# Gate and beta projection in the input-projection phase: column-tiled fp32 matmuls read straight from the raw weight tile, with the semaphore hand-offs around them

A Trainium2 kernel in raw Bass, reviewed for correctness before it was run.

## The reference

~~~python
import jax, jax.numpy as jnp
from jax import lax
import numpy as np
D_MODEL = 1024
BATCH = 1
SEQ = 2048
DEPTH = 1
GRID_W = 64
CTX_LEN = 256
MIX_W = D_MODEL
HEAD_DIM = 64
GDN_W = MIX_W // 2
HGRN_W = MIX_W - GDN_W
GDN_HEADS = GDN_W // HEAD_DIM
HGRN_HEADS = HGRN_W // HEAD_DIM
CONV_W = 3
CHUNK = 64
D_FF = 4 * D_MODEL
N_MOD = 6
EPS = 1e-6
LB_FLOOR = 1e-30
IN_SIZES = (3 * GDN_W, GDN_W, 4 * GDN_HEADS, HGRN_W, HGRN_W, HGRN_W, HGRN_W, HGRN_W)
N_IN = 4 * GDN_W + 4 * GDN_HEADS + 5 * HGRN_W
kernel_name = 'hybrid_gdn_hgrn2_prefix_dit'
def rms_norm(x, g):
    xf = x.astype(jnp.float32)
    y = xf * lax.rsqrt(jnp.mean(xf * xf, axis=-1, keepdims=True) + EPS)
    return (y * g.astype(jnp.float32)).astype(x.dtype)
def head_rms(o, g):
    return o * lax.rsqrt(jnp.mean(o * o, axis=-1, keepdims=True) + EPS) * g.astype(jnp.float32)
def modulate(h, shift, scale):
    return h * (1 + scale) + shift
def split_proj(p):
    idx, acc = [], 0
    for s in IN_SIZES[:-1]:
        acc += s
        idx.append(acc)
    return jnp.split(p, idx, axis=-1)
def heads(z, n_heads):
    b, t, _ = z.shape
    return z.reshape(b, t, n_heads, -1).transpose(0, 2, 1, 3)
def merge_heads(z):
    b, h, t, d = z.shape
    return z.transpose(0, 2, 1, 3).reshape(b, t, h * d)
def flip_t(z):
    return jnp.flip(z, axis=2)
def to_col_major(z):
    b, l, ch = z.shape
    rows = l // GRID_W
    return z.reshape(b, rows, GRID_W, ch).transpose(0, 2, 1, 3).reshape(b, l, ch)
def from_col_major(z):
    b, l, ch = z.shape
    rows = l // GRID_W
    return z.reshape(b, GRID_W, rows, ch).transpose(0, 2, 1, 3).reshape(b, l, ch)
def short_conv(z, w):
    return lax.conv_general_dilated(
        z, w[:, None, :], window_strides=(1,), padding=((CONV_W // 2, CONV_W // 2),),
        dimension_numbers=('NWC', 'WIO', 'NWC'), feature_group_count=z.shape[-1])
def l2norm(z):
    return z * lax.rsqrt(jnp.sum(z * z, axis=-1, keepdims=True) + EPS)
def masked_exp(diff, mask):
    return jnp.where(mask, jnp.exp(jnp.where(mask, diff, 0.0)), 0.0)
def gated_delta_chunked(q, k, v, log_g, beta, s0):
    b, h, t, dk = q.shape
    dv = v.shape[-1]
    n = t // CHUNK
    rs = lambda z: z.reshape(b, h, n, CHUNK, *z.shape[3:])
    q, k, v, log_g, beta = rs(q), rs(k), rs(v), rs(log_g), rs(beta)
    gam = jnp.cumsum(log_g, axis=-1)
    incl = jnp.tril(jnp.ones((CHUNK, CHUNK), bool))
    strict = jnp.tril(jnp.ones((CHUNK, CHUNK), bool), -1)
    diff = gam[..., :, None] - gam[..., None, :]
    dec_incl = masked_exp(diff, incl)
    dec_strict = jnp.where(strict, dec_incl, 0.0)
    kb = k * beta[..., None]
    m = jnp.einsum('bhnid,bhnjd->bhnij', kb, k) * dec_strict
    a = m + jnp.eye(CHUNK, dtype=q.dtype)
    u = lax.linalg.triangular_solve(a, v * beta[..., None], left_side=True, lower=True, unit_diagonal=True)
    w = lax.linalg.triangular_solve(a, kb * jnp.exp(gam)[..., None], left_side=True, lower=True, unit_diagonal=True)
    qk = jnp.einsum('bhnid,bhnjd->bhnij', q, k) * dec_incl
    q_dec = q * jnp.exp(gam)[..., None]
    k_dec = k * jnp.exp(gam[..., -1:] - gam)[..., None]
    g_last = jnp.exp(gam[..., -1])
    def step(s, xs):
        u_c, w_c, qk_c, qd_c, kd_c, gl_c = xs
        v_new = u_c - jnp.einsum('bhck,bhkv->bhcv', w_c, s)
        o = jnp.einsum('bhck,bhkv->bhcv', qd_c, s) + jnp.einsum('bhij,bhjv->bhiv', qk_c, v_new)
        s = gl_c[..., None, None] * s + jnp.einsum('bhck,bhcv->bhkv', kd_c, v_new)
        return s, o
    xs = tuple(jnp.moveaxis(z, 2, 0) for z in (u, w, qk, q_dec, k_dec, g_last))
    s_fin, o = lax.scan(step, s0, xs)
    return jnp.moveaxis(o, 0, 2).reshape(b, h, t, dv), s_fin
def hgrn2_chunked(q, k, v, log_f, s0):
    b, h, t, dk = q.shape
    dv = v.shape[-1]
    n = t // CHUNK
    rs = lambda z: z.reshape(b, h, n, CHUNK, *z.shape[3:])
    q, k, v, log_f = rs(q), rs(k), rs(v), rs(log_f)
    bc = jnp.cumsum(log_f, axis=3)
    q_dec = q * jnp.exp(bc)
    k_dec = k * jnp.exp(bc[..., -1:, :] - bc)
    f_last = jnp.exp(bc[..., -1, :])
    incl = jnp.tril(jnp.ones((CHUNK, CHUNK), bool))[..., None]
    def step(s, xs):
        q_c, k_c, v_c, b_c, qd_c, kd_c, fl_c = xs
        diff = b_c[:, :, :, None, :] - b_c[:, :, None, :, :]
        dec = masked_exp(diff, incl)
        a = jnp.einsum('bhid,bhjd,bhijd->bhij', q_c, k_c, dec)
        o = jnp.einsum('bhck,bhkv->bhcv', qd_c, s) + jnp.einsum('bhij,bhjv->bhiv', a, v_c)
        s = fl_c[..., None] * s + jnp.einsum('bhck,bhcv->bhkv', kd_c, v_c)
        return s, o
    xs = tuple(jnp.moveaxis(z, 2, 0) for z in (q, k, v, bc, q_dec, k_dec, f_last))
    s_fin, o = lax.scan(step, s0, xs)
    return jnp.moveaxis(o, 0, 2).reshape(b, h, t, dv), s_fin
def two_way(scan_fn, ctx_f, ctx_b, lat_f, lat_b, s0):
    oc_f, sc_f = scan_fn(*ctx_f, s0)
    oc_b, sc_b = scan_fn(*tuple(flip_t(z) for z in ctx_b), s0)
    ol_f, _ = scan_fn(*lat_f, sc_f)
    ol_b, _ = scan_fn(*tuple(flip_t(z) for z in lat_b), sc_b)
    return oc_f + flip_t(oc_b), ol_f + flip_t(ol_b)
def gdn_inputs(qkv, ab, conv_w, a_log, dt_bias):
    qkv = jax.nn.silu(short_conv(qkv.astype(jnp.float32), conv_w.astype(jnp.float32)))
    q, k, v = jnp.split(qkv, 3, axis=-1)
    q = l2norm(heads(q, GDN_HEADS)) * HEAD_DIM ** -0.5
    k = l2norm(heads(k, GDN_HEADS))
    v = heads(v, GDN_HEADS)
    b, t, _ = ab.shape
    ab = ab.astype(jnp.float32).reshape(b, t, 4, GDN_HEADS)
    log_g = -jnp.exp(a_log.astype(jnp.float32)) * jax.nn.softplus(ab[:, :, 0:2] + dt_bias.astype(jnp.float32))
    beta = jax.nn.sigmoid(ab[:, :, 2:4])
    return q, k, v, log_g.transpose(2, 0, 3, 1), beta.transpose(2, 0, 3, 1)
def hgrn_inputs(q, f_f, f_b, i, lb):
    q = heads(jax.nn.silu(q.astype(jnp.float32)), HGRN_HEADS) * HEAD_DIM ** -0.5
    v = heads(i.astype(jnp.float32), HGRN_HEADS)
    ks, lfs = [], []
    for d, fz in enumerate((f_f, f_b)):
        z = heads(fz.astype(jnp.float32), HGRN_HEADS)
        lbd = lb[d].astype(jnp.float32).reshape(HGRN_HEADS, 1, HEAD_DIM)
        log_lb = jnp.log(jnp.maximum(lbd, LB_FLOOR))
        lfs.append(jnp.logaddexp(log_lb, jnp.log1p(-lbd) + jax.nn.log_sigmoid(z)))
        ks.append((1 - lbd) * jax.nn.sigmoid(-z))
    return q, v, ks, lfs
def mixer(h_ctx, h_lat, w_in, conv_w, a_log, dt_bias, gdn_g, hgrn_g, lb, w_out, need_ctx):
    dt = h_lat.dtype
    b = h_lat.shape[0]
    pc = split_proj(h_ctx @ w_in)
    pl = split_proj(h_lat @ w_in)
    qc, kc, vc, gc, bc = gdn_inputs(pc[0], pc[2], conv_w, a_log, dt_bias)
    ql, kl, vl, gl, bl = gdn_inputs(pl[0], pl[2], conv_w, a_log, dt_bias)
    s0a = jnp.zeros((b, GDN_HEADS, HEAD_DIM, HEAD_DIM), jnp.float32)
    oa_c, oa_l = two_way(gated_delta_chunked,
                         (qc, kc, vc, gc[0], bc[0]), (qc, kc, vc, gc[1], bc[1]),
                         (ql, kl, vl, gl[0], bl[0]), (ql, kl, vl, gl[1], bl[1]), s0a)
    hq_c, hv_c, hk_c, hf_c = hgrn_inputs(pc[3], pc[4], pc[5], pc[6], lb)
    hq_l, hv_l, hk_l, hf_l = hgrn_inputs(*tuple(to_col_major(z) for z in pl[3:7]), lb)
    s0b = jnp.zeros((b, HGRN_HEADS, HEAD_DIM, HEAD_DIM), jnp.float32)
    ob_c, ob_l = two_way(hgrn2_chunked,
                         (hq_c, hk_c[0], hv_c, hf_c[0]), (hq_c, hk_c[1], hv_c, hf_c[1]),
                         (hq_l, hk_l[0], hv_l, hf_l[0]), (hq_l, hk_l[1], hv_l, hf_l[1]), s0b)
    def merge(oa, ob, ga, gb, col_major):
        ya = merge_heads(head_rms(oa, gdn_g)) * jax.nn.silu(ga.astype(jnp.float32))
        yb = merge_heads(head_rms(ob, hgrn_g))
        if col_major:
            yb = from_col_major(yb)
        yb = yb * jax.nn.sigmoid(gb.astype(jnp.float32))
        return jnp.concatenate([ya, yb], axis=-1).astype(dt) @ w_out
    y_lat = merge(oa_l, ob_l, pl[1], pl[7], True)
    y_ctx = merge(oa_c, ob_c, pc[1], pc[7], False) if need_ctx else None
    return y_ctx, y_lat
def sq_relu_mlp(h, w1, w2):
    return jnp.square(jax.nn.relu(h @ w1)) @ w2
def setup_inputs(seed: int = 0) -> dict:
    key = jax.random.key(seed)
    ks = jax.random.split(key, 20)
    nrm = lambda k, shape, s: jax.random.normal(k, shape, jnp.float32) * s
    x = nrm(ks[0], (BATCH, SEQ, D_MODEL), 1.0)
    c = nrm(ks[1], (BATCH, D_MODEL), 1.0)
    ctx = nrm(ks[2], (BATCH, CTX_LEN, D_MODEL), 1.0)
    c_ctx = nrm(ks[3], (D_MODEL,), 1.0)
    w_mod = nrm(ks[4], (DEPTH, D_MODEL, N_MOD * D_MODEL), D_MODEL ** -0.5)
    b_mod = nrm(ks[5], (DEPTH, N_MOD * D_MODEL), 0.02)
    norm1_g = 1.0 + nrm(ks[6], (DEPTH, D_MODEL), 0.05)
    norm2_g = 1.0 + nrm(ks[7], (DEPTH, D_MODEL), 0.05)
    w_in = nrm(ks[8], (DEPTH, D_MODEL, N_IN), D_MODEL ** -0.5)
    conv_w = nrm(ks[9], (DEPTH, CONV_W, 3 * GDN_W), CONV_W ** -0.5)
    a_log = jnp.log(jax.random.uniform(ks[10], (DEPTH, 2, GDN_HEADS), jnp.float32, 1.0, 16.0))
    dt_bias = jnp.log(jnp.expm1(jax.random.uniform(ks[11], (DEPTH, 2, GDN_HEADS), jnp.float32, 1e-3, 1e-1)))
    gdn_norm_g = 1.0 + nrm(ks[12], (DEPTH, HEAD_DIM), 0.05)
    hgrn_norm_g = 1.0 + nrm(ks[13], (DEPTH, HEAD_DIM), 0.05)
    lb_logits = nrm(ks[14], (DEPTH, 2, HGRN_W), 0.5)
    w_out = nrm(ks[15], (DEPTH, MIX_W, D_MODEL), MIX_W ** -0.5)
    w_mlp1 = nrm(ks[16], (DEPTH, D_MODEL, D_FF), D_MODEL ** -0.5)
    w_mlp2 = nrm(ks[17], (DEPTH, D_FF, D_MODEL), D_FF ** -0.5)
    final_g = 1.0 + nrm(ks[18], (D_MODEL,), 0.05)
    return {'x': x, 'c': c, 'ctx': ctx, 'c_ctx': c_ctx, 'w_mod': w_mod, 'b_mod': b_mod,
            'norm1_g': norm1_g, 'norm2_g': norm2_g, 'w_in': w_in, 'conv_w': conv_w,
            'a_log': a_log, 'dt_bias': dt_bias, 'gdn_norm_g': gdn_norm_g, 'hgrn_norm_g': hgrn_norm_g,
            'lb_logits': lb_logits, 'w_out': w_out, 'w_mlp1': w_mlp1, 'w_mlp2': w_mlp2, 'final_g': final_g}
def reference(x, c, ctx, c_ctx, w_mod, b_mod, norm1_g, norm2_g, w_in, conv_w, a_log, dt_bias,
              gdn_norm_g, hgrn_norm_g, lb_logits, w_out, w_mlp1, w_mlp2, final_g):
    p = jax.nn.softmax(lb_logits.astype(jnp.float32), axis=0)
    lower_bounds = jnp.maximum(jnp.cumsum(p, axis=0) - p[0:1], 0.0)
    sc_lat = jax.nn.silu(c)
    sc_ctx = jax.nn.silu(c_ctx)
    x_lat, x_ctx = x, ctx
    for l in range(DEPTH):
        need_ctx = l < DEPTH - 1
        m_lat = jnp.split((sc_lat @ w_mod[l] + b_mod[l])[:, None, :], N_MOD, axis=-1)
        m_ctx = jnp.split(sc_ctx @ w_mod[l] + b_mod[l], N_MOD, axis=-1)
        h_lat = modulate(rms_norm(x_lat, norm1_g[l]), m_lat[0], m_lat[1])
        h_ctx = modulate(rms_norm(x_ctx, norm1_g[l]), m_ctx[0], m_ctx[1])
        y_ctx, y_lat = mixer(h_ctx, h_lat, w_in[l], conv_w[l], a_log[l], dt_bias[l],
                             gdn_norm_g[l], hgrn_norm_g[l], lower_bounds[l], w_out[l], need_ctx)
        x_lat = x_lat + m_lat[2] * y_lat
        h_lat = modulate(rms_norm(x_lat, norm2_g[l]), m_lat[3], m_lat[4])
        x_lat = x_lat + m_lat[5] * sq_relu_mlp(h_lat, w_mlp1[l], w_mlp2[l])
        if need_ctx:
            x_ctx = x_ctx + m_ctx[2] * y_ctx
            h_ctx = modulate(rms_norm(x_ctx, norm2_g[l]), m_ctx[3], m_ctx[4])
            x_ctx = x_ctx + m_ctx[5] * sq_relu_mlp(h_ctx, w_mlp1[l], w_mlp2[l])
    return rms_norm(x_lat, final_g)
_drawn_inputs = setup_inputs
def setup_inputs(seed=0):
    import zlib
    import numpy as np
    out = dict(_drawn_inputs(seed))
    spreads = {}
    factors = {'ctx': 6.992, 'c_ctx': 5.646, 'gdn_norm_g': 3.738, 'hgrn_norm_g': 4.815}
    for name, (base, spread) in spreads.items():
        noise = np.random.default_rng([zlib.crc32(name.encode()), seed]).standard_normal(out[name].shape)
        drawn = base * np.exp(spread * noise) if base else spread * noise
        out[name] = __import__('jax').numpy.asarray(drawn.astype(out[name].dtype))
    for name, factor in factors.items():
        out[name] = (out[name] * factor).astype(out[name].dtype)
    return out
~~~

## The kernel before

This version passed the check below.

Parts that the change does not touch are left out, as marked.

~~~python
from contextlib import ExitStack
import numpy as np
import concourse.bass as bass
from concourse import mybir
from concourse.alu_op_type import AluOpType as ALU
F32 = mybir.dt.float32
F32R = mybir.dt.float32r
I32 = mybir.dt.int32
ACT = mybir.ActivationFunctionType
AX_X = mybir.AxisListType.X
ds = bass.ds
P = 128
D = 1024
KT = D // P
SEQ, CTX = 2048, 256
TOK = CTX + SEQ
HD = 64
HEADS = 8
PAIRS = HEADS // 2
GRID_W = 64
ROWS = SEQ // GRID_W
CH = 64
NCH = TOK // CH
CCH = CTX // CH
SPOS = CTX + SEQ + CTX
C2 = 128
NL2, NC2 = SEQ // C2, CTX // C2
FF = 4 * D
FT = FF // P
TB = 512
NB = SEQ // TB
EPS = 1e-6
LB_FLOOR = 1e-30
V_BMOD, V_G1, V_G2, V_GF, V_CONV, V_LB, V_GDN, V_HGRN, V_END = 0, 48, 56, 64, 72, 108, 116, 117, 118
K_ID, K_ONE, K_BD = 0, 1, 2
K_INCL, K_EYE, K_L1T, K_LV, K_SEL, K_LAST = 3, 4, 5, 6, 16, 18
K_PAIR = 20
K_PICK = K_PAIR + 7
K_SPREAD = K_PICK + 1
NW_SUM = SEQ // P
K_END = K_SPREAD + NW_SUM
# ... lines 42 to 75 left out
def phase_front(nc, e):
    RING, UR = 12, 3
    BLOCKS = [(2, 8, M_XSHIFT)] + [(4, 0, M_SHIFT1)] * NB
    T0 = [0, 2, 6, 10, 14]
    NT = 18
    with nc.cleanup_on_exit(), ExitStack() as ctx:
        def sb(n, s, dt=F32):
            return ctx.enter_context(nc.sbuf_tensor(n, s, dt))
        def sem(n):
            return nc.alloc_semaphore(name="n_" + n)
# ... lines 86 to 93 left out
        mp = ctx.enter_context(nc.psum_tensor("n_mp", [P, 4, 512], F32))
        pt = ctx.enter_context(nc.psum_tensor("n_pt", [P, 3, 512], F32))
        cc = ctx.enter_context(nc.psum_tensor("n_cc", [P, 512], F32))
        C_SC, C_MOD = V_END, V_END + 16
# ... lines 98 to 119 left out
        with nc.Block() as block:
            @block.sync
            def _(sp):
# ... lines 123 to 145 left out
                sp.dma_start(e.p_raw[:, 0, :, 0:AB_W], e.w_in[0].rearrange("(k p) n -> p k n", p=P)[:, :, AB_COL:AB_COL + AB_W]
                             ).then_inc(e.p_w_in[0], 16)
                sp.dma_start(e.p_raw[:, 1], e.w_in[0].rearrange("(k p) n -> p k n", p=P)[:, :, 0:P]).then_inc(e.p_w_in[1], 16)
                load_x(3)
                load_x(4)
# ... lines 151 to 273 left out
            def _(dve):
# ... lines 275 to 279 left out
                lg = e.cols[:, V_LB:V_LB + 8]
                dve.tensor_tensor(tmp[:, :], lg, lg, ALU.subtract).then_inc(chain, 1)
                dve.wait_ge(lbe, 1)
                dve.reciprocal(tmp[:, :], tmp2[:, :]).then_inc(chain, 1)
                dve.wait_ge(chain, 2)
                dve.tensor_tensor(tmp[:, :], tmp[:, :], tmp2[:, :], ALU.mult).then_inc(chain, 1)
                dve.wait_ge(chain, 3)
                dve.tensor_tensor(tmp[:, :], tmp[:, :], tmp[:, :], ALU.subtract).then_inc(chain, 1)
                dve.wait_ge(chain, 4)
                dve.tensor_scalar(e.lbf[:, :], tmp[:, :], 0.0, LB_FLOOR, ALU.max, ALU.max)
# ... lines 290 to 326 left out
                def low(b, k):
# ... lines 328 to 331 left out
                    dve.scalar_tensor_tensor(e.h_lo[b][:, k, :], ur[:, g % UR, 0:n], e.mod[:, s0 + k:s0 + k + 1],
                                             e.h_hi[b][:, k, :].bitcast(F32), ALU.add, ALU.subtract).then_inc(lo_ready, 1)
                inverse(0)
                square(1)
# ... lines 336 to 360 left out
KINDS = [("q", 0, True), ("k", 512, True), ("v", 1024, True), ("ga", 1536, False),
         ("hq", 2080, False), ("hff", 2592, True), ("hfb", 3104, True), ("hv", 3616, True), ("gb", 4128, False)]
AB_COL, AB_W = 2048, 4 * HEADS
TILES = 4
PW = TOK + 4
def phase_project(nc, e):
    with ExitStack() as ctx:
        def sb(n, s, dt=F32):
            return ctx.enter_context(nc.sbuf_tensor(n, s, dt))
        def sem(n):
            return ctx.enter_context(nc.semaphore(n))
        raw = e.p_raw
        whi = sb("p_whi", [P, 2, KT, P], F32R)
        wlo = sb("p_wlo", [P, 2, KT, P], F32R)
        yrow = [sb("p_y%d" % u, [P, TOK]) for u in range(2)]
        srow = sb("p_s", [P, TOK])
        rt = sb("p_rt", [P, 2, TB])
        par = sb("p_par", [P, 4])
        pg = ctx.enter_context(nc.psum_tensor("p_pg", [P, 5, 512], F32))
        pn = ctx.enter_context(nc.psum_tensor("p_pn", [P, 3, 512], F32))
        mw, macc = sb("p_mw", [P, 2, TB]), sb("p_macc", [P, TB])
        w_in = e.p_w_in
        mw_in = [sem("p_mw_in0"), sem("p_mw_in1")]
        m_part, m_acc, m_sums = sem("p_m_part"), sem("p_m_acc"), sem("p_m_sums")
        w_hi, w_lo = sem("p_w_hi"), sem("p_w_lo")
        group_full, group_free = sem("p_full"), sem("p_free")
        par_ready, begun, conv_a = sem("p_par_ready"), sem("p_begun"), sem("p_conv_a")
        y_ready = [sem("p_yr%d" % u) for u in range(2)]
        y_out = [sem("p_yout%d" % u) for u in range(2)]
        act_y, sq_ready, ss_done, root_ready, inv_ready, mul_done = (
            sem("p_acty"), sem("p_sq"), sem("p_ss"), sem("p_root"), sem("p_inv"), sem("p_mul"))
        ab_out = sem("p_ab_out")
        ab_a, ab_d = sem("p_ab_a"), sem("p_ab_d")
        win = e.w_in[0].rearrange("(k p) n -> p k n", p=P)
        wmod = e.w_mod[0].rearrange("(k p) n -> p k n", p=P)
        MC = 8
        modps = pg[:, 0, 480:512]
        def blocks_of(has_ctx):
            out = [(0, CTX, 0, 1, None)] if has_ctx else []
            return out + [(b + 1, TB, CTX + TB * b, CTX + 2 + TB * b, b) for b in range(NB)]
        FULL = blocks_of(True)
        QKV, QK = 3 * TILES, 2 * TILES
        pgf = pg[:, :, :].rearrange("p b t -> p (b t)")
        AL = TB + CTX // 4
        ab_y, ab_g, ab_m, ab_c = (yrow[1][:, x * AL:(x + 1) * AL] for x in range(4))
        def group_no(m, j):
            return 5 + 5 * m + j + 1
# ... lines 408 to 413 left out
        def walk(one_kind):
            b = Count()
            b.tile, b.group, b.out, b.ready, b.acty, b.par, b.mul = 1 + QKV, 5 + 5 * QKV, 64 * QKV // 2, QKV // 2, 5 * QKV, 0, 5 * QK
            for kind, col, has in KINDS[3:]:
                one_kind(kind, col, has, b)
                n = len(blocks_of(has))
                b.tile += TILES
                b.group += n * TILES
                b.out += 16 * TILES // 2 * {"hff": 4, "hfb": 4}.get(kind, 1)
                b.ready += TILES // 2
# ... lines 424 to 431 left out
                s = e.sga if kind == "ga" else e.sgb
                return [(s[ds(t, 1), :, :], yrow[u][:, 0:SEQ])]
            if kind == "hq":
                return [(e.shq[ds(t, 1), :, :], yrow[u][:, 0:SEQ])]
            if kind == "hv":
                return [(e.shv[ds(t, 1), :, :], yrow[u][:, :])]
            d = 0 if kind == "hff" else 1
            out = []
            for s, row in ((e.shf, yrow[u]), (e.shk, srow)):
                for h in range(2):
                    out.append((s[ds(t * 2 + h, 1), d * HD:(d + 1) * HD, :], row[h * HD:(h + 1) * HD, :]))
            return out
        with nc.Block() as block:
            @block.sync
            def _(sp):
                sp.wait_ge(w_lo, 1)
                sp.dma_start(raw[:, 0], win[:, :, P:2 * P]).then_inc(w_in[0], 16)
                def load(m):
                    sp.wait_ge(w_lo, m + 2)
                    sp.dma_start(raw[:, (m + 1) % 2], win[:, :, (m + 2) * P:(m + 3) * P]).then_inc(w_in[(m + 1) % 2], 16)
                def store_ab(dst, rows, src, d):
                    dst = dst.rearrange("c h t -> h c t")
                    for q in range(4):
                        r = src[32 * q + rows:32 * q + rows + HEADS, :].rearrange("h (c t) -> h c t", t=CH)
                        n = TB // CH
                        at = q if d == 0 else NCH + q
                        sp.dma_start(dst[:, CCH + n * q:CCH + n * (q + 1)], r[:, 0:n]).then_inc(ab_out, 16)
                        sp.dma_start(dst[:, at:at + 1], r[:, n:n + 1]).then_inc(ab_out, 16)
                load(0)
                sp.wait_ge(ab_a, 5)
                for d in range(2):
# ... lines 463 to 467 left out
                def store(m):
# ... lines 469 to 471 left out
                    for h in range(2):
                        d = e.skqv[t % 2 * HD:(t % 2 + 1) * HD, :, t // 2 * 2 + (1, 0, 2)[k] * PAIRS + h, :]
                        r = y[h * HD:(h + 1) * HD, :].rearrange("p (c t) -> p c t", t=CH)
                        sp.dma_start(d[:, 0:NCH, :], r).then_inc(y_out[m % 2], 16)
                        sp.dma_start(d[:, NCH:NCH + CCH, :], r[:, 0:CCH]).then_inc(y_out[m % 2], 16)
# ... lines 477 to 481 left out
                def one_kind(kind, col, has, b):
                    with sp.Fori(0, TILES // 2) as i:
                        for u in range(2):
                            step = {"ga": 2 * P + AB_W, "gb": 0}.get(kind, 2 * P)
                            nxt = i * step + (col + (u + 2) * P) if step else col + (u + 2) * P
                            src = win[:, :, ds(nxt, P)]
                            sp.wait_ge(w_lo, i * 2 + (b.tile + u + 1))
                            q = (b.tile + u) % 2
                            sp.dma_start(raw[:, q], src).then_inc(w_in[q], 16)
                            sp.wait_ge(y_ready[u], i + (b.ready + 1))
                            for dst, src in dst_of(kind, i, u):
                                sp.dma_start(dst.rearrange("o p t -> (o p) t"), src).then_inc(y_out[u], 16)
                last = walk(one_kind)
                for u in range(2):
                    sp.wait_ge(y_out[u], last.out)
                sp.wait_ge(w_in[0], 16 * 20)
                sp.wait_ge(w_in[1], 16 * 19)
            @block.tensor
            def _(pe):
                def group(q, blk, m):
                    bank, n, _, _, _ = blk
                    for k in range(KT):
                        for j, (w, h) in enumerate(((whi, e.h_hi), (whi, e.h_lo), (wlo, e.h_hi))):
                            last = nc.tensor.matmul(pg[0:m, bank, 0:n], w[:, q, k, 0:m], h[bank][:, k, :],
                                                    start=(k == 0 and j == 0), stop=(k == KT - 1 and j == 2))
                    last.then_inc(group_full, 1)
                pe.wait_ge(w_lo, 1)
                for blk in blocks_of(True):
                    group(0, blk, P)
                def sums(m, j):
                    s = 5 * m + j
                    pe.wait_ge(sq_ready, s + 1)
                    if s >= 3:
                        pe.wait_ge(root_ready, s - 2)
                    _, w, at, _, _ = FULL[j]
                    nc.tensor.matmul(pn[:, s % 3, 0:w], e.onebd, srow[:, at:at + w], start=True, stop=True).then_inc(ss_done, 1)
                def mod_sums(c, released):
                    pe.wait_ge(m_acc, c + 1)
                    pe.wait_ge(group_free, released)
                    for s in range(TB // P):
                        last = nc.tensor.matmul(modps[:, c * 4 + s:c * 4 + s + 1], macc[:, s * P:(s + 1) * P],
                                                e.ones[:, 0:1], start=True, stop=True)
                    last.then_inc(m_sums, 1)
                for m in range(QKV):
                    pe.wait_ge(w_lo, m + 2)
                    for j, blk in enumerate(FULL):
                        pe.wait_ge(group_free, bank_read(m - 1, j) if m else j + 1)
                        group((m + 1) % 2, blk, P)
                        if j == 0 and 1 <= m <= QK:
                            sums(m - 1, 3)
# ... lines 532 to 541 left out
                def one_kind(kind, col, has, b):
# ... lines 543 to 545 left out
                    with pe.Fori(0, TILES // 2) as i:
                        for u in range(2):
                            pe.wait_ge(w_lo, i * 2 + (b.tile + u + 1))
                            for j, blk in enumerate(bl):
                                pe.wait_ge(group_free, i * (2 * n) + (b.group + u * n + j - n + 1 + (late if j < 3 else 0)))
                                group((b.tile + u) % 2, blk, P)
                    c = [kd[0] for kd in KINDS].index(kind)
# ... lines 553 to 575 left out
                        pool.wait_ge(m_part, done + 1)
                        nc.gpsimd.tensor_tensor(macc[:, :], macc[:, :], w, ALU.add).then_inc(m_part, 1)
                        done += 2
                    pool.wait_ge(m_part, done)
                    if k == KT - 1:
                        pool.sem_inc(m_acc, 1)
                    if x + 2 < MC * KT:
                        load(x + 2)
            @block.scalar
            def _(act):
                def split(q, n_in, groups, m=P):
                    act.wait_ge(w_in[q], n_in)
                    if groups is not None:
                        act.wait_ge(group_full, groups)
                    nc.scalar.activation(whi[:, q, :, 0:m], raw[:, q, :, 0:m], ACT.Copy).then_inc(w_hi, 1)
                act.wait_ge(w_in[0], 16)
                nc.scalar.activation(whi[:, 0].rearrange("p k (q r) -> p k q r", q=4),
                                     raw[:, 0, :, 0:AB_W].unsqueeze(2).to_broadcast([P, KT, 4, AB_W]), ACT.Copy).then_inc(w_hi, 1)
                split(1, 16, None)
                for j, (bank, _, _, _, lat) in enumerate(FULL):
                    act.wait_ge(group_full, j + 1)
                    for q in (range(4) if lat is None else (lat,)):
                        r = slice(32 * q, 32 * q + 32)
                        src = pg[r, bank, CH * q:CH * (q + 1)] if lat is None else pg[r, bank, :]
                        to = slice(TB, AL) if lat is None else slice(0, TB)
                        nc.scalar.activation(ab_g[r, to], src, ACT.Identity, bias=e.dtb[r, :])
                        last = nc.scalar.activation(ab_y[r, to], src, ACT.Sigmoid)
                    last.then_inc(group_free, 1)
                act.wait_ge(group_free, 5)
                act.sem_inc(ab_a, 5)
                z = ab_m
                nc.scalar.activation(z, ab_g, ACT.Abs).then_inc(ab_a, 1)
                act.wait_ge(ab_a, 6)
# ... lines 609 to 611 left out
                def begin(m, j):
                    bank, w, at, _, _ = FULL[j]
                    act.wait_ge(group_full, group_no(m, j))
                    if j == 0:
                        if m == 1:
                            act.wait_ge(ab_out, 16 * 32)
                        elif m:
                            act.wait_ge(y_out[m % 2], 64 * (m // 2))
                    nc.scalar.activation(yrow[m % 2][:, at:at + w], pg[:, bank, 0:w], ACT.Copy, scale=tap(m, 1)).then_inc(begun, 1)
                def silu(m, j):
                    _, w, at, _, _ = FULL[j]
# ... lines 623 to 664 left out
                def one_kind(kind, col, has, b):
                    bl = blocks_of(has)
                    n = len(bl)
                    with act.Fori(0, TILES // 2) as i:
                        for u in range(2):
# ... lines 670 to 672 left out
                            def full(j):
                                act.wait_ge(group_full, i * (2 * n) + (b.group + u * n + j + 1))
                            for j, (bank, w, at, _, lat) in enumerate(bl):
                                full(j)
# ... lines 677 to 693 left out
                                last = nc.scalar.activation(put(yrow[u]), src, f)
                                if kind in ("hff", "hfb"):
                                    last = nc.scalar.activation(put(srow), src, ACT.Sigmoid, scale=-1.0)
                                last.then_inc(group_free, 1)
                            act.wait_ge(group_free, i * (2 * n) + (b.group + (u + 1) * n))
                            act.sem_inc(act_y, n)
                            if kind in ("ga", "hv", "gb"):
                                act.sem_inc(y_ready[u], 1)
                walk(one_kind)
            @block.vector
            def _(dve):
                def split(q, n, m=P):
                    dve.wait_ge(w_hi, n)
                    dve.tensor_tensor(wlo[:, q, :, 0:m], raw[:, q, :, 0:m], whi[:, q, :, 0:m].bitcast(F32),
                                      ALU.subtract).then_inc(w_lo, 1)
                dve.wait_ge(w_hi, 1)
                dve.tensor_tensor(wlo[:, 0].rearrange("p k (q r) -> p k q r", q=4),
                                  raw[:, 0, :, 0:AB_W].unsqueeze(2).to_broadcast([P, KT, 4, AB_W]),
                                  whi[:, 0].bitcast(F32).rearrange("p k (q r) -> p k q r", q=4), ALU.subtract).then_inc(w_lo, 1)
                split(1, 2)
                g, m = ab_g, ab_m
                dve.wait_ge(ab_a, 6)
                dve.tensor_scalar(g, g, 0.0, None, ALU.max).then_inc(ab_d, 1)
                dve.wait_ge(ab_d, 1)
                dve.wait_ge(ab_a, 8)
                dve.tensor_tensor(g, g, m, ALU.add).then_inc(ab_d, 1)
                dve.wait_ge(ab_d, 2)
                dve.tensor_scalar(g, g, e.nexpa[:, :], None, ALU.mult).then_inc(ab_d, 1)
                dve.wait_ge(ab_d, 3)
                dve.memset(m, 1.0).then_inc(ab_d, 1)
                dve.wait_ge(ab_d, 4)
                dve.memset(m[:, 0:AL:CH], 0.0).then_inc(ab_d, 1)
                dve.wait_ge(ab_d, 5)
                dve.tensor_tensor_scan(ab_c, m, g, 0.0, ALU.mult, ALU.add).then_inc(ab_d, 1)
                dve.wait_ge(ab_d, 6)
                dve.memset(m[:, 0:AL:CH], 1.0).then_inc(ab_d, 1)
                dve.memset(m[:, CH - 1:AL:CH], 0.0).then_inc(ab_d, 1)
                dve.wait_ge(ab_d, 8)
                dve.tensor_tensor_scan(g[:, ::-1], m[:, ::-1], g[:, ::-1], 0.0, ALU.mult, ALU.add).then_inc(ab_d, 1)
# ... lines 733 to 798 left out
HB = HEADS // 2
Q_GAM, Q_CN, Q_BETA, Q_KDEC, Q_EG, Q_EGO, Q_REST = range(7)
# ... lines 801 to 835 left out
def phase_gdn(nc, e):
    with nc.cleanup_on_exit(), ExitStack() as ctx:
        def sb(n, s, dt=F32):
            return ctx.enter_context(nc.sbuf_tensor(n, s, dt))
        def sem(n):
            return nc.alloc_semaphore(name=n)
        W = [2, PAIRS, CH]
# ... lines 843 to 855 left out
        pa, pc, pb, pd = (ctx.enter_context(nc.psum_tensor("g_p" + n, [P, 2, *W], F32)) for n in "acbd")
# ... lines 857 to 881 left out
        def sources_first(t):
            return t.rearrange("p g (k b) t -> p k g b t", k=2)
        def steps(eng, first, body):
            first()
            body(None, 0, True, False, True)
# ... lines 887 to 904 left out
        with nc.Block() as block:
            @block.sync
            def _(sp):
                prime(sp, o_out)
                def load_rows(i, n):
                    for g in range(2):
                        v = e.sgam[g][ds(chunks(i, n)[g], 1)].rearrange("c (a h) t -> h c a t", h=2)
                        for h in range(2):
                            sp.dma_start(grow[h * HD:(h + 1) * HD, g:g + 1],
                                         v[h].unsqueeze(0).to_broadcast([HD, 1, PAIRS, CH])).then_inc(grow_in, 16)
                def load_kqa(i, n):
                    for g in range(2):
# ... lines 917 to 1264 left out
            def _(pool):
                def gaps(i, n):
# ... lines 1267 to 1270 left out
                    if i is not None or n:
                        pool.wait_ge(exp_ready, at(i, n, 1, 0))
                    nc.gpsimd.tensor_tensor(dd[:, :, :, :], grow[:, :, :, :], col(cola[:, Q_GAM]), ALU.subtract).then_inc(d_ready, 1)
                def seeds(i, n):
                    nc.gpsimd.tensor_tensor(c2[:, :, :, :], wide(K_EYE), col(cola[:, Q_BETA]), ALU.mult).then_inc(c_ready, 1)
# ... lines 1276 to 1320 left out
            def _(dve):
# ... lines 1322 to 1361 left out
                def body(i, n, a, c, pre):
# ... lines 1363 to 1392 left out
                    def residual_end():
                        dve.wait_ge(z_half, at(i, m, 1, 1))
                        dve.wait_ge(kv_turned, at(i, m, 1, 1))
                        dve.tensor_tensor(heads_first(z), heads_first(z), pb[:, :, 1], ALU.subtract).then_inc(z_ready, 1)
                    def carried():
                        dve.wait_ge(qs_done, at(i, m, 1, 1))
# ... lines 1399 to 1454 left out
def phase_hgrn_context(nc, e):
    with ExitStack() as ctx:
        def sb(n, s, dt=F32):
            return ctx.enter_context(nc.sbuf_tensor(n, s, dt))
        def sem(n):
            return ctx.enter_context(nc.semaphore(n))
        k, v = e.c_rows["k"], e.c_rows["v"]
        kt, vt = sb("c_kt", [P, NC2 * HEADS, P]), sb("c_vt", [P, NC2 * PAIRS, P])
        ps = ctx.enter_context(nc.psum_tensor("c_ps", [P, 8, 512], F32))
# ... lines 1464 to 1505 left out
def phase_hgrn_chunks(nc, e):
    with nc.cleanup_on_exit(), ExitStack() as ctx:
        def sb(n, s, dt=F32):
            return ctx.enter_context(nc.sbuf_tensor(n, s, dt))
        def sem(n):
            return nc.alloc_semaphore(name=n)
# ... lines 1512 to 1517 left out
        W = [HEADS, C2]
        NP = NL2 // 2
        NA = L2 - 1
# ... lines 1521 to 1527 left out
        pf, pb = (ctx.enter_context(nc.psum_tensor(f"b_p{n}", [P, 2, HEADS, HD], F32)) for n in "fb")
        px = ctx.enter_context(nc.psum_tensor("b_px", [P, 2, HEADS, HD], F32))
        py = ctx.enter_context(nc.psum_tensor("b_py", [P, PAIRS, C2], F32))
# ... lines 1531 to 1542 left out
        def got(i, j, per):
            return (j // 2 + 1) * per if i is None else i * per + (j // 2 + 1) * per
        def half(t, l, which):
            return t.rearrange("p h (b w s) -> p h b w s", w=2, s=1 << l)[:, :, :, which, :]
        def blocks(g, p, l):
# ... lines 1548 to 1552 left out
        def factor(g, p, l, which):
            v = blocks(g, p, l).rearrange("p h (b w) -> p h b w", w=2)[:, :, :, which]
            return v.unsqueeze(3).to_broadcast([P, HEADS, C2 >> l + 1, 1 << l])
        def steps(eng, first, body):
            first()
            body(None, 0, True, False, True)
# ... lines 1559 to 1578 left out
        with nc.Block() as block:
# ... lines 1580 to 1825 left out
            def _(act):
# ... lines 1827 to 1837 left out
                def level(g, i, m, l):
                    p = m % 2
                    act.wait_ge(k_up[g], at(i, m, L2, l + 1))
                    nc.scalar.activation(half(km[g][p][hi], l, 1), half(ks[g][p][hi, :, ::-1], l, 1), ACT.Copy).then_inc(km_up[g], 1)
                    if l == L2 - 1:
                        act.wait_ge(level_done[g], at(i, m, L2, L2))
# ... lines 1844 to 2007 left out
def phase_hgrn_states(nc, e):
    NS = NC2 + NL2
    with ExitStack() as ctx:
        def sb(n, s, dt=F32):
            return ctx.enter_context(nc.sbuf_tensor("s_" + n, s, dt))
        def sem(n):
            return ctx.enter_context(nc.semaphore("s_" + n))
        st = sb("st", [P, 4, NL2, HD])
        o, sq = sb("o", [P, 2, SEQ]), sb("sq", [P, SEQ])
        R = 2 * NW_SUM
        rt, gs = sb("rt", [R, 2, P]), sb("gs", [P, 1 + NL2, HEADS])
        yb, gb = sb("yb", [P, 2, SEQ]), sb("gb", [P, 2, SEQ])
        ps = ctx.enter_context(nc.psum_tensor("s_ps", [P, SEQ], F32))
        pn = ctx.enter_context(nc.psum_tensor("s_pn", [R, P], F32))
        bc = ctx.enter_context(nc.psum_tensor("s_bc", [P, 3, TB], F32))
# ... lines 2023 to 2200 left out
def phase_recurrences(nc, e):
    with ExitStack() as ctx:
        e.delta = ctx.enter_context(nc.sbuf_tensor("h_delta", [P, NC2 + NL2, HEADS, HD], F32))
        e.gtot = ctx.enter_context(nc.sbuf_tensor("h_gtot", [P, NC2 + NL2, HEADS], F32))
        e.oi = ctx.enter_context(nc.sbuf_tensor("h_oi", [P, PAIRS, SEQ], F32))
# ... lines 2206 to 2209 left out
        e.c_in = {n: ctx.enter_context(nc.semaphore("c_in_" + n)) for n in "fkv"}
        e.c_ones, e.c_scanned, e.c_decayed = (ctx.enter_context(nc.semaphore("c_" + n)) for n in ("ones", "scanned", "decayed"))
        with ExitStack() as first:
            e.b_rows = {n: [first.enter_context(nc.sbuf_tensor(f"b_{n}{g}0", [P, PAIRS if n == "v" else HEADS, C2], F32))
                            for g in range(2)] for n in "fkqv"}
            e.b_in = {n: [first.enter_context(nc.semaphore(f"b_{n}_in{g}0")) for g in range(2)] for n in "fkqv"}
# ... lines 2216 to 2218 left out
        e.s_stored = [e.kept.enter_context(nc.semaphore("s_st%d" % i)) for i in range(2)]
        e.y_stored = [e.kept.enter_context(nc.semaphore("y_st%d" % i)) for i in range(2)]
        e.y_load = [e.kept.enter_context(nc.semaphore("y_load%d" % i)) for i in range(2)]
        phase_hgrn_states(nc, e)
UPB = 4
PLAIN = {0: (0, 0), 2: (1, 0), 3: (0, 1), 5: (1, 1)}
MIXED = {4: 0, 1: 1, 6: 2}
PRE_AT = [75 + 12 * t for t in range(7)] + [171 + 13 * t for t in range(8)] + [281]
PRE_PIECES = {3: (0, 1), 4: (2,), 5: (3, 4), 6: (5, 6), 7: (7,)}
PRE_STORE = 9
T_HIGH = (2, 3, 4, 5, 6, 7, 8)
T_LOW = (3, 4, 5, 6, 8, 9, 10)
LATE_PREP = {3: (0, 1), 4: (2, 3), 5: (4, 5), 6: (6,)}
def join_operands(eng, t, done, count):
    b11, t2, b21, t3, b12, t4, b22 = (t(q) for q in range(7))
    eng.tensor_tensor(t3, b22, b12, ALU.subtract).then_inc(done, 1)
    eng.wait_ge(done, count + 1)
    eng.tensor_tensor(b12, b12, b11, ALU.subtract).then_inc(done, 1)
    eng.tensor_tensor(t2, t3, b11, ALU.add).then_inc(done, 1)
    eng.wait_ge(done, count + 3)
    eng.tensor_tensor(t4, b21, t2, ALU.subtract).then_inc(done, 1)
    return count + 4
def join_piece(eng, t, k, done, base):
    b11, t2, b21, t3, b12, t4, b22 = (t(q) for q in range(7))
    if k == 0:
        eng.tensor_tensor(t3, b22, b12, ALU.subtract).then_inc(done, 1)
    if k == 1:
        eng.wait_ge(done, base + 1)
        eng.tensor_tensor(b12, b12, b11, ALU.subtract).then_inc(done, 1)
    if k == 2:
        eng.wait_ge(done, base + 1)
        eng.tensor_tensor(t2, t3, b11, ALU.add).then_inc(done, 1)
    if k == 3:
        eng.wait_ge(done, base + 3)
        eng.tensor_tensor(t4, b21, t2, ALU.subtract).then_inc(done, 1)
def quadrants(w, kk):
    return w.rearrange("(h k p) (n c) -> k p n h c", h=2, p=P, n=2)[kk]
def phase_merge(nc, e):
    G = TB // CH
    with ExitStack() as ctx:
        def sb(n, s, dt=F32):
            return ctx.enter_context(nc.sbuf_tensor(n, s, dt))
        def sem(n):
            return ctx.enter_context(nc.semaphore(n))
# ... lines 2263 to 2270 left out
        pt = ctx.enter_context(nc.psum_tensor("y_pt", [P, 2, PAIRS, TB], F32))
# ... lines 2272 to 2282 left out
        with nc.Block() as block:
# ... lines 2284 to 2329 left out
            def _(act):
# ... lines 2331 to 2351 left out
                act.dma_start(e.o_gate[:, :].rearrange("p (k d) -> p k d", k=KT),
                              e.sgate[0:KT, :].unsqueeze(0).to_broadcast([P, KT, P])).then_inc(gate_in, 16)
                square(1)
                roots(1)
# ... lines 2356 to 2384 left out
            def _(dve):
# ... lines 2386 to 2394 left out
                def w_low(kk):
                    dve.wait_ge(wo_hi, kk + 1)
                    dve.tensor_tensor(t_lo[:, :, kk, :], lo32[:, :, kk, :], t_hi[:, :, kk, :].bitcast(F32), ALU.subtract).then_inc(wo_lo, 1)
                def add(b):
                    p = b % 2
# ... lines 2400 to 2436 left out
def phase_out(nc, e):
    FC = FF // D
    with ExitStack() as ctx:
        def sb(n, s, dt=F32):
            return ctx.enter_context(nc.sbuf_tensor("o_" + n, s, dt))
        def sem(n):
            return ctx.enter_context(nc.semaphore("o_" + n))
# ... lines 2444 to 2452 left out
        bank = ctx.enter_context(nc.psum_tensor("o_pg", [P, 4, TB], F32))
        pt = ctx.enter_context(nc.psum_tensor("o_pt", [P, 4, TB], F32))
        BX, BY, BV, BZ = range(4)
        BANK = (BX, BY, BX, BY, BV, BZ, BV)
# ... lines 2457 to 2471 left out
        N = M2 + FC * NW
        SETS = [0, M1, M1 + N1 // 2] + [M2 + NW * c for c in range(FC)]
        LAST_OF = {at - 1: k for k, at in enumerate(SETS) if k}
# ... lines 2475 to 2518 left out
        with nc.Block() as block:
            @block.sync
            def _(sp):
# ... lines 2522 to 2601 left out
                sp.dma_start(gate[:, :].rearrange("p (k d) -> p k d", k=KT),
                             e.sgate[3 * KT:4 * KT, :].unsqueeze(0).to_broadcast([P, KT, P])).then_inc(g2_in, 16)
                for i in range(N + 2):
                    last, first = i in LAST_OF, i - 1 in LAST_OF
                    for q in range(7):
# ... lines 2607 to 2633 left out
                        if q == 5 and i == M2 + 3:
                            sp.wait_ge(pre_gated, 64)
                            sp.dma_start(gate[:, :], e.final_g.unsqueeze(0).to_broadcast([P, D])).then_inc(gf_in, 16)
                for k in range(3):
                    sp.wait_ge(xm_out[k], 16 * len(range(k, N - M2, 3)))
            @block.gpsimd
            def _(pool):
                def mix_start(i):
# ... lines 2642 to 2647 left out
                    pool.wait_ge(mixed, 4 * i + 1)
                    nc.gpsimd.tensor_tensor(mix[:, 1], mix[:, 0], a11, ALU.subtract).then_inc(mixed, 1)
                def mix_turn(i):
                    nc.gpsimd.tensor_tensor(operand(i, 3), operand(i, 0), operand(i, 3), ALU.subtract).then_inc(mixed, 1)
                def mix_end(i):
                    if i:
                        pool.wait_ge(s_lo_ready, 7 * i)
                    pool.wait_ge(mixed, 4 * i + 2)
                    nc.gpsimd.tensor_tensor(mix[:, 2], operand(i, 2), mix[:, 1], ALU.subtract).then_inc(mixed, 1)
                def x_add(i, ready, src, m, n):
                    pool.wait_ge(ready, i + 1)
# ... lines 2659 to 2749 left out
            def _(act):
# ... lines 2751 to 2761 left out
                def take_p1(i):
                    act.wait_ge(product, 7 * i + 1)
                    act.wait_ge(u3_ready, i)
                    if i and is_x(i - 1):
                        act.wait_ge(x_added, 3 * x_before(i - 1) + 1)
                    nc.scalar.activation(part[:, 0], bank[:, BX, :], ACT.Copy).then_inc(p1_ready, 1)
                def f_free(eng, i):
                    n = i - M1
# ... lines 2770 to 2779 left out
                def f_unit(i, q):
                    t = f_tile(i)
                    if q == 2:
                        act.wait_ge(product, 7 * i + 3)
                        f_free(act, i)
                        nc.scalar.activation(t[:, 0, 0], quarter(bank[:, BX, :]), ACT.Relu).then_inc(c11_act, 1)
                        act.wait_ge(c11_act, i - M1 + 1)
                        nc.scalar.activation(t[:, 0, 0], t[:, 0, 0], ACT.Square).then_inc(f_ready, 1)
# ... lines 2788 to 2869 left out
            def _(dve):
# ... lines 2871 to 2884 left out
                def combine(i, q):
                    dve.wait_ge(product, 7 * i + q + 1)
                    if q == 1:
# ... lines 2888 to 2890 left out
                        else:
                            f_free(i)
                        dve.tensor_tensor(place(i, "u2"), like(i, bank[:, BY, :]), like(i, part[:, 0]), ALU.add).then_inc(u2_ready, 1)
                    if q == 2 and is_x(i):
                        x_got(dve, i)
                        t = x_tile(i)[:, 0, 0:TB]
                        dve.tensor_tensor(t, bank[:, BX, :], t, ALU.add).then_inc(c11_dve, 1)
                    if q == 3:
                        dve.tensor_tensor(place(i, "u3"), like(i, bank[:, BY, :]), like(i, part[:, 0]), ALU.add).then_inc(u3_ready, 1)
                    if q == 4:
                        dve.wait_ge(u3_ready, i + 1)
                        dve.tensor_tensor(place(i, "c22"), like(i, bank[:, BV, :]), place(i, "u3"), ALU.add).then_inc(c22_ready, 1)
                    if q == 5:
                        dve.wait_ge(c22_ready, i + 1)
                        dve.tensor_tensor(place(i, "c21"), like(i, bank[:, BZ, :]), place(i, "u3"), ALU.add).then_inc(c21_ready, 1)
                    if q == 6:
                        dve.wait_ge(u2_ready, i + 1)
                        dve.tensor_tensor(place(i, "c12"), like(i, bank[:, BV, :]), place(i, "u2"), ALU.add).then_inc(c12_ready, 1)
                def s_low(i, q):
                    dve.wait_ge(s_hi_ready, 7 * i + q + 1)
                    dve.tensor_tensor(s_lo[:, q], operand(i, q), s_hi[:, q].bitcast(F32), ALU.subtract).then_inc(s_lo_ready, 1)
                def t_low(s, q):
                    dve.wait_ge(t_hi_ready, 7 * (s - 1) + q + 1)
                    dve.tensor_tensor(t_lo[:, q], lo32[:, q], t_hi[:, q].bitcast(F32), ALU.subtract).then_inc(t_lo_ready, 1)
                def inverse(i):
                    n = i if i < M1 else NW + i - (N - NW)
# ... lines 2917 to 2943 left out
def phase_tail(nc, e):
    with ExitStack() as ctx:
        t_at = nc.sbuf_base + 7 * 4 * TB * 4
        e.o_t_hi = ctx.enter_context(nc.sbuf_tensor("o_t_hi", [P, 7, 4, TB], F32R))
        e.o_t_lo = ctx.enter_context(nc.sbuf_tensor("o_t_lo", [P, 7, 4, TB], F32R))
        e.o_t_raw = nc.alloc_sbuf_tensor_at("o_t_raw", [P, 7, 4, TB], F32, offset=t_at)
        e.o_raw = ctx.enter_context(nc.sbuf_tensor("o_raw", [P, 2, 4, TB], F32))
        e.o_gate = nc.alloc_sbuf_tensor_at("o_gate", [P, D], F32, offset=e.o_gate_at)
        e.o_raw_in = [ctx.enter_context(nc.semaphore("o_raw%d" % i)) for i in range(2)]
# ... lines 2953 to 2958 left out
def program(nc, a):
# ... lines 2960 to 2965 left out
    with ExitStack() as ctx:
        def dram(n, s):
            return nc.dram_tensor("scr_" + n, s, F32, kind="Internal").ap()
        def sb(n, s, dt=F32):
            return ctx.enter_context(nc.sbuf_tensor(n, s, dt))
# ... lines 2971 to 2988 left out
        with ExitStack() as hctx:
            e.p_w_in = [hctx.enter_context(nc.semaphore("p_w_in%d" % i)) for i in range(2)]
            e.p_raw = hctx.enter_context(nc.sbuf_tensor("p_raw", [P, 2, KT, P], F32))
            e.h_at = {}
            def token_blocks(name):
                out = []
                for b in range(1 + NB):
                    e.h_at[name + str(b)] = nc.sbuf_base
                    out.append(hctx.enter_context(nc.sbuf_tensor(name + str(b), [P, KT, TB if b else CTX], F32R)))
# ... lines 2998 to 3004 left out
INPUTS = ["x", "c", "ctx", "c_ctx", "w_mod", "b_mod", "norm1_g", "norm2_g", "w_in", "conv_w", "a_log", "dt_bias",
          "gdn_norm_g", "hgrn_norm_g", "lb_logits", "w_out", "w_mlp1", "w_mlp2", "final_g"]
def kernel(**inputs):
# ... lines 3008 to 3012 left out
    a = {n: nc.dram_tensor("in_" + n, v.shape, F32, kind="ExternalInput").ap() for n, v in arrays.items()}
    a["out"] = nc.dram_tensor("out_y", (1, SEQ, D), F32, kind="ExternalOutput").ap()
# ... lines 3015 to 3018 left out
~~~

## The change

The 32 gate and beta columns used to be replicated four times, split into high and low float32r parts, and multiplied at full width for every token block, although each quadrant of the result is used for only one latent block and a quarter of the context block. The change multiplies the unsplit fp32 columns directly by the high and low activation parts. Four 32-column tiles work on four token ranges, so each quadrant receives only the range it needs. The ScalarE and VectorE splits for this tile disappear, plain increments keep `w_hi` and `w_lo` on their old counts, and a new semaphore `ab_read` tells the load queue when the raw slot is free.

~~~diff
--- before.py
+++ after.py
@@ -388,9 +388,9 @@
         y_ready = [sem("p_yr%d" % u) for u in range(2)]
         y_out = [sem("p_yout%d" % u) for u in range(2)]
         act_y, sq_ready, ss_done, root_ready, inv_ready, mul_done = (
             sem("p_acty"), sem("p_sq"), sem("p_ss"), sem("p_root"), sem("p_inv"), sem("p_mul"))
-        ab_out = sem("p_ab_out")
+        ab_out, ab_read = sem("p_ab_out"), sem("p_ab_read")
         ab_a, ab_d = sem("p_ab_a"), sem("p_ab_d")
         win = e.w_in[0].rearrange("(k p) n -> p k n", p=P)
         wmod = e.w_mod[0].rearrange("(k p) n -> p k n", p=P)
         MC = 8
@@ -443,9 +443,9 @@
             return out
         with nc.Block() as block:
             @block.sync
             def _(sp):
-                sp.wait_ge(w_lo, 1)
+                sp.wait_ge(ab_read, 1)
                 sp.dma_start(raw[:, 0], win[:, :, P:2 * P]).then_inc(w_in[0], 16)
                 def load(m):
                     sp.wait_ge(w_lo, m + 2)
                     sp.dma_start(raw[:, (m + 1) % 2], win[:, :, (m + 2) * P:(m + 3) * P]).then_inc(w_in[(m + 1) % 2], 16)
@@ -504,11 +504,25 @@
                         for j, (w, h) in enumerate(((whi, e.h_hi), (whi, e.h_lo), (wlo, e.h_hi))):
                             last = nc.tensor.matmul(pg[0:m, bank, 0:n], w[:, q, k, 0:m], h[bank][:, k, :],
                                                     start=(k == 0 and j == 0), stop=(k == KT - 1 and j == 2))
                     last.then_inc(group_full, 1)
-                pe.wait_ge(w_lo, 1)
-                for blk in blocks_of(True):
-                    group(0, blk, P)
+                def narrow():
+                    steps = [(0, lambda q: slice(CH * q, CH * q + CH), lambda q: 0), (None, lambda q: slice(0, TB), lambda q: q + 1)]
+                    for first, cols_of, bank_of in steps:
+                        for k in range(KT):
+                            for half in (e.h_hi, e.h_lo):
+                                for q in range(4):
+                                    bank, c = bank_of(q), cols_of(q)
+                                    last = nc.tensor.matmul(pg[32 * q:32 * q + AB_W, bank, c], raw[:, 0, k, 0:AB_W],
+                                                            half[bank][:, k, c].bitcast(F32),
+                                                            start=(k == 0 and half is e.h_hi), stop=(k == KT - 1 and half is e.h_lo))
+                                    if first is None and k == KT - 1 and half is e.h_lo:
+                                        last.then_inc(group_full, 1)
+                        if first is not None:
+                            last.then_inc(group_full, 1)
+                pe.wait_ge(w_in[0], 16)
+                narrow()
+                pe.sem_inc(ab_read, 1)
                 def sums(m, j):
                     s = 5 * m + j
                     pe.wait_ge(sq_ready, s + 1)
                     if s >= 3:
@@ -587,11 +601,9 @@
                     act.wait_ge(w_in[q], n_in)
                     if groups is not None:
                         act.wait_ge(group_full, groups)
                     nc.scalar.activation(whi[:, q, :, 0:m], raw[:, q, :, 0:m], ACT.Copy).then_inc(w_hi, 1)
-                act.wait_ge(w_in[0], 16)
-                nc.scalar.activation(whi[:, 0].rearrange("p k (q r) -> p k q r", q=4),
-                                     raw[:, 0, :, 0:AB_W].unsqueeze(2).to_broadcast([P, KT, 4, AB_W]), ACT.Copy).then_inc(w_hi, 1)
+                act.sem_inc(w_hi, 1)
                 split(1, 16, None)
                 for j, (bank, _, _, _, lat) in enumerate(FULL):
                     act.wait_ge(group_full, j + 1)
                     for q in (range(4) if lat is None else (lat,)):
@@ -705,12 +717,9 @@
                 def split(q, n, m=P):
                     dve.wait_ge(w_hi, n)
                     dve.tensor_tensor(wlo[:, q, :, 0:m], raw[:, q, :, 0:m], whi[:, q, :, 0:m].bitcast(F32),
                                       ALU.subtract).then_inc(w_lo, 1)
-                dve.wait_ge(w_hi, 1)
-                dve.tensor_tensor(wlo[:, 0].rearrange("p k (q r) -> p k q r", q=4),
-                                  raw[:, 0, :, 0:AB_W].unsqueeze(2).to_broadcast([P, KT, 4, AB_W]),
-                                  whi[:, 0].bitcast(F32).rearrange("p k (q r) -> p k q r", q=4), ALU.subtract).then_inc(w_lo, 1)
+                dve.sem_inc(w_lo, 1)
                 split(1, 2)
                 g, m = ab_g, ab_m
                 dve.wait_ge(ab_a, 6)
                 dve.tensor_scalar(g, g, 0.0, None, ALU.max).then_inc(ab_d, 1)
~~~

## The check

The check is the build for the chip, then a run in the instruction-level simulator with its race detector on. The run must end, and the outputs must be finite and agree with the reference within bounds. The ways it can end:

A. it passes
B. a data race: two accesses to the same memory (SBUF, PSUM or DRAM) that nothing orders, a PSUM bank conflict among them
C. a semaphore race: a wait that different increments can meet, or an increment or clear that is not ordered with a wait and can change what the wait sees
D. deadlock or hang: instructions wait on each other for ever, whether the build finds the cycle, the simulator stops, or the run times out
E. NaN or inf turns up in an output or on the way
F. wrong values: finite, but they differ from the reference by more than the check allows
G. a read of memory that was never written or still holds another tile's data, or an access out of bounds
H. the build refuses the kernel: no space, an operand or instruction that the hardware rules do not allow, or a check of the builder such as low-precision accumulation
I. the chip stops the program with an error

## The review, before the run

**Raw slot 0.** The front phase fills `e.p_raw[:, 0, :, 0:AB_W]` and raises `w_in[0]` to 16. TensorE waits with `pe.wait_ge(w_in[0], 16)`, so the first read is ordered. The next write is SP's first instruction, `sp.dma_start(raw[:, 0], win[:, :, P:2 * P])`, which covers the same 32 columns.

That DMA now waits only for `ab_read`, raised by a bare `pe.sem_inc(ab_read, 1)` after `narrow()`. The increment is not attached to a matmul, and TensorE does not wait for its own completion first. The Trainium skill's PSUM page says a sequencer-only increment waits for earlier instructions to be dispatched, not finished. It requires the signal on the producing engine instruction or on a drain.

`narrow()` issues 2 × 8 × 2 × 4 = 128 matmuls and TensorE's queue is 64 deep, so the increment can fire with many still pending. The last ones read `raw[:, 0, 7, 0:32]`. SP has no other wait before the DMA, so nothing orders that overwrite after those reads.

The old code closed this with `w_lo`, attached to the VectorE split that read the slot. Two other bare increments visible here first wait on completion: `act.wait_ge(group_free, 5)` before `act.sem_inc(ab_a, 5)`, and `pool.wait_ge(m_part, done)` before `pool.sem_inc(m_acc, 1)`. Here `pe.wait_ge(group_full, 5)` is missing. This is the least trusted place.

**`w_hi`, `w_lo`.** `act.sem_inc(w_hi, 1)` and `dve.sem_inc(w_lo, 1)` release no data. `split(1, 2)` needs `w_hi` at 2, hence the real ScalarE split. `load(0)` needs `w_lo` at 2, hence the real VectorE split. Later counts are unchanged. `whi[:, 0]` and `wlo[:, 0]` have no early reader now.

**`w_in[0]`.** The second increment follows `ab_read`, which follows TensorE's wait in program order, so only the front DMA can meet the wait for 16. The closing counts of 20 and 19 loads still hold.

**`group_full`.** The context step gives one increment on its last matmul. The latent step gives one per `q` at `k == KT - 1` with `h_lo`. The total is 5, in the order ScalarE expects: `j + 1` is bank `j`, and latent block `q` is bank `q + 1`, quadrant `q`. Matmuls complete in order, so one increment on the last context matmul covers all four quadrants.

**PSUM.** The context writes `pg[32q:32q+32, 0, 64q:64q+64]`, exactly what ScalarE reads. The four open groups in bank 0 lie in different quadrants, so their `start` flags clear separate zero regions. Latent groups use separate banks. ScalarE reads bank 0 while TensorE writes banks 1 to 4. Reuse in the `m` loop waits on `group_free >= j + 1`.

**Operands and numerics.** Both operands are fp32, the high and low parts through `.bitcast(F32)`. Contraction is 128 rows, the output 32 partitions, and the moving width 64 or 512, within a bank. The product is w·(h_hi + h_lo), which loses nothing against the three-product form. Start partitions 0, 32, 64 and 96 are legal column tiles. A stricter builder rule for partition 96 is the remaining build risk.

**Deadlock.** TensorE needs only the front DMA, SP needs TensorE, and ScalarE and VectorE need slot 1, which is already loading. There is no cycle.

Chances: A 15%, B 63%, C 3%, D 2%, E 1%, F 3%, G 1%, H 11%, I 1%.

Forecast: B

## The result

The version failed with a data race.

~~~text
RaceCondition: Single-core race (core 0)
WRITE(p_raw) without proper synchronization with prior op READ(p_raw) which is PE instruction #284, but this WRITE is only synchronized with PE instructions through #212. The current op is SDMA packets on HWDGE queue of SP (qSPDynamicHW) engines 0,1,2,3,4,5,6,7,8,9,10,11,12,13,14,15 (#31 on engine 0).
Prior Instruction I-1492 :  PE Matmult out=[dt.float32@p_pg_set+247808:[[2560, 32], [1, 512]]] in=[dt.float32@h_lo4_set:[[4096, 128], [1, 512]], dt.float32@p_raw_set:[[2048, 128], [1, 32]]] start_tensor_calc=False stop_tensor_calc=False tile_size=(128, 32) tile_position=(0, 96) 
Current Instruction I-994 :  SP DMACopy wait:S[p_ab_read]>=1 out=[dt.float32@p_raw_set:[[2048, 128], [128, 8], [1, 128]]] in=[dt.float32@in_w_in_set+128:[[4640, 128], [593920, 8], [1, 128]]] queue=qSPDynamicHW mode=Copy oob_is_err=True cce_op=AluOpType.bypass single_packet=False ant_dge_precooked=True  update:S[p_w_in0]+=16
~~~

## The repair

A later version passed the same check. Against the failing version:

~~~diff
--- before.py
+++ after.py
@@ -383,19 +383,19 @@
         mw_in = [sem("p_mw_in0"), sem("p_mw_in1")]
         m_part, m_acc, m_sums = sem("p_m_part"), sem("p_m_acc"), sem("p_m_sums")
         w_hi, w_lo = sem("p_w_hi"), sem("p_w_lo")
         group_full, group_free = sem("p_full"), sem("p_free")
         par_ready, begun, conv_a = sem("p_par_ready"), sem("p_begun"), sem("p_conv_a")
         y_ready = [sem("p_yr%d" % u) for u in range(2)]
         y_out = [sem("p_yout%d" % u) for u in range(2)]
         act_y, sq_ready, ss_done, root_ready, inv_ready, mul_done = (
             sem("p_acty"), sem("p_sq"), sem("p_ss"), sem("p_root"), sem("p_inv"), sem("p_mul"))
-        ab_out, ab_read = sem("p_ab_out"), sem("p_ab_read")
+        ab_out = sem("p_ab_out")
         ab_a, ab_d = sem("p_ab_a"), sem("p_ab_d")
         win = e.w_in[0].rearrange("(k p) n -> p k n", p=P)
         wmod = e.w_mod[0].rearrange("(k p) n -> p k n", p=P)
         MC = 8
         modps = pg[:, 0, 480:512]
         def blocks_of(has_ctx):
             out = [(0, CTX, 0, 1, None)] if has_ctx else []
             return out + [(b + 1, TB, CTX + TB * b, CTX + 2 + TB * b, b) for b in range(NB)]
         FULL = blocks_of(True)
@@ -438,19 +438,19 @@
             d = 0 if kind == "hff" else 1
             out = []
             for s, row in ((e.shf, yrow[u]), (e.shk, srow)):
                 for h in range(2):
                     out.append((s[ds(t * 2 + h, 1), d * HD:(d + 1) * HD, :], row[h * HD:(h + 1) * HD, :]))
             return out
         with nc.Block() as block:
             @block.sync
             def _(sp):
-                sp.wait_ge(ab_read, 1)
+                sp.wait_ge(group_full, 5)
                 sp.dma_start(raw[:, 0], win[:, :, P:2 * P]).then_inc(w_in[0], 16)
                 def load(m):
                     sp.wait_ge(w_lo, m + 2)
                     sp.dma_start(raw[:, (m + 1) % 2], win[:, :, (m + 2) * P:(m + 3) * P]).then_inc(w_in[(m + 1) % 2], 16)
                 def store_ab(dst, rows, src, d):
                     dst = dst.rearrange("c h t -> h c t")
                     for q in range(4):
                         r = src[32 * q + rows:32 * q + rows + HEADS, :].rearrange("h (c t) -> h c t", t=CH)
                         n = TB // CH
@@ -515,19 +515,18 @@
                                     last = nc.tensor.matmul(pg[32 * q:32 * q + AB_W, bank, c], raw[:, 0, k, 0:AB_W],
                                                             half[bank][:, k, c].bitcast(F32),
                                                             start=(k == 0 and half is e.h_hi), stop=(k == KT - 1 and half is e.h_lo))
                                     if first is None and k == KT - 1 and half is e.h_lo:
                                         last.then_inc(group_full, 1)
                         if first is not None:
                             last.then_inc(group_full, 1)
                 pe.wait_ge(w_in[0], 16)
                 narrow()
-                pe.sem_inc(ab_read, 1)
                 def sums(m, j):
                     s = 5 * m + j
                     pe.wait_ge(sq_ready, s + 1)
                     if s >= 3:
                         pe.wait_ge(root_ready, s - 2)
                     _, w, at, _, _ = FULL[j]
                     nc.tensor.matmul(pn[:, s % 3, 0:w], e.onebd, srow[:, at:at + w], start=True, stop=True).then_inc(ss_done, 1)
                 def mod_sums(c, released):
                     pe.wait_ge(m_acc, c + 1)
~~~

## Which parts matter

Each of these was run through the same check:

- only the part of the repair at lines 447 to 447 (from `sp.wait_ge(ab_read, 1)`) of the failing version: passed the check
- only the part of the repair at lines 524 to 524 (from `pe.sem_inc(ab_read, 1)`) of the failing version: deadlocked ("DeadlockException: Deadlock detected! / simulate(): machine quiescent with 47 timeline(s) still parked — deadlock: /   core 0 I-1601: parked on DeviceAcquire { device: Engine { engine: PE, component: WAIT_STAGE }, role: OTHER, parts: DeviceParts { mask: 65535, mode: 0 } }")

## Why

**The fault.** SP's first instruction in the projection phase is the DMA into `raw[:, 0]`, and its only guard is `sp.wait_ge(ab_read, 1)`. That semaphore comes from a bare `pe.sem_inc(ab_read, 1)` after `narrow()`. The increment is not attached to any matmul, and TensorE waits for no matmul's completion before it. It therefore shows that TensorE's instruction stream reached that line, not that the matmuls reading `raw[:, 0, k, 0:AB_W]` have finished.

The code before the change was safe. SP waited for `w_lo` at 1, and that increment was attached to the VectorE subtraction that read the slot. The VectorE instruction itself waited for `w_hi`, attached to the ScalarE copy that also read it. The change made TensorE the slot's reader and replaced the completion signal with an unattached one.

**Reading the message.** The output offset 247808 in `p_pg` is 96 × 2560 + 2048, which is partition 96, bank 4, so `q` is 3 in the second step. The `p_raw` and `h_lo4` operands carry no offset, so `k` is 0 and `half` is `e.h_lo`. This is the last matmul that reads the `k` = 0 slice of the weights.

Step one issues 8 × 2 × 4 = 64 matmuls, and this one is the eighth of step two, so it is number 72 in `narrow()`. The tool numbers it #284 and says the DMA is synchronised only through #212, and 284 − 212 = 72. If each matmul takes one number, the first is #213, so the increment ordered none of the 128 matmuls before the DMA. The overwrite covers all eight `k` slices and 128 columns, so it includes the 32 columns being read.

**The repair.** `sp.wait_ge(group_full, 5)` removes the fault. All `group_full` increments in the code shown are attached to matmuls. `narrow()` gives one for the context step and four in the last round of the latent step. The fifth is on the last matmul, `k` = 7, `h_lo`, `q` = 3. The skill's TensorE page says matmuls complete in program order, so a count of 5 means every read of the slot is over. This cures the hazard and does not merely quiet the checker.

The run with only the line 447 part passed, so that line alone suffices. Removing `pe.sem_inc(ab_read, 1)` and the `ab_read` declaration is cleanup.

Removing the increment alone deadlocked. SP's first instruction then waits on `ab_read`, which nothing raises, so slot 0 is never reloaded. Later in TensorE's code, at `m` = 1, `pe.wait_ge(w_lo, m + 2)` needs the split of that reloaded slot. SP's `store_ab` transfers also lie behind the blocked instruction. So SP holds up the others, and SP itself waits for an increment that no longer exists.

**Not settled.** The message does not show which instruction I-1601 is, or at which wait TensorE was held. Keeping `ab_read` and putting `pe.wait_ge(group_full, 5)` before its increment should order the DMA too, but that was not run. No run shows wrong numbers from this race.

## On a chip

It can do harm: the load may replace the 32 gate and beta columns with columns 128 to 159 of `w_in` while queued matmuls still read them, giving wrong gates and betas without an error. This rests on the Trainium skill's PSUM page, which says a sequencer-only increment can fire while matmuls are in flight, and on the code; no chip run is shown, so how often the DMA would win is unknown.

## The review in hindsight

The review named both the fault and the letter. The deciding step was asking what raises the new semaphore: "The increment is not attached to a matmul, and TensorE does not wait for its own completion first." It then checked that "SP has no other wait before the DMA", which left the overwrite unordered.

Comparing the line with other bare increments that do wait first, such as `act.wait_ge(group_free, 5)` before `act.sem_inc(ab_a, 5)`, also pointed to the missing wait. The repair uses the wait that the review called missing, `group_full` at 5, placed on SP.

The review pictured the tail of `narrow()` as exposed and named the `k` = 7 reads. The message names a `k` = 0 read, and its numbers fit all 128 matmuls being unordered. That difference does not touch the argument. The 11% kept for a build refusal, over partition 96, is answered by the message: the simulator ran a matmul with tile_position (0, 96).

## What to carry to other kernels

When a change moves the reading of a buffer to another engine, check that the signal freeing the buffer is attached to the new last reader or to a later compute instruction of that engine (on TensorE, a later matmul), or comes on or after an explicit drain of that engine, or after a wait on that reader's completion. A bare semaphore increment after a run of matmuls, with no wait on their completion and no drain before it, says only that they were dispatched. Look first for an existing semaphore already attached to the last reader: here waiting for `group_full` at 5 was by itself enough to pass the check. Change the waiter before deleting an old increment, because deleting the increment alone left the waiter stuck.
